# A change to a kernel

A Trainium2 kernel in raw Bass. Each change is traced through the code before it is run; then its result is given, and at the end why.

## The inputs

From the reference program:

~~~python
D_MODEL = 1024
BATCH = 1
SEQ = 512
DEPTH = 2
DEC_BATCH = 1
DEC_SEQ = 32
PAST_LEN = 256
CHUNK = 64
Q_BLOCK = 128
EPS = 1e-6
POOL_GROUPS = 4
POOL_GROUP_DIM = 64
POOL_WIDTH = POOL_GROUPS * POOL_GROUP_DIM
POOL_WINDOWS = (2, 4, 8, 16)
POOL_HIST = 15
MLA_HEADS = 8
MLA_Q_LORA = 256
MLA_KV_LORA = 128
MLA_NOPE = 64
MLA_ROPE = 32
MLA_V = 64
MLA_QK = MLA_NOPE + MLA_ROPE
ROPE_THETA = 10000.0
SB_HEADS = 4
SB_HEAD_DIM = 64
SB_WIDTH = SB_HEADS * SB_HEAD_DIM
N_BRANCH = 3
IN_SPLITS = (POOL_WIDTH, MLA_Q_LORA, MLA_KV_LORA, MLA_ROPE, SB_WIDTH, SB_WIDTH, SB_WIDTH, N_BRANCH * D_MODEL)
IN_COLS = POOL_WIDTH + MLA_Q_LORA + MLA_KV_LORA + MLA_ROPE + 3 * SB_WIDTH + N_BRANCH * D_MODEL
N_GROUPS = 4
EXPERTS_PER_GROUP = 4
N_EXPERTS = N_GROUPS * EXPERTS_PER_GROUP
TOP_K = 2
D_EXPERT = 256
kernel_name = "hybrid_streaming_encoder_step"
~~~

The reference program's inputs, by name, type and shape:

~~~text
x_prompt: float32 [1, 512, 1024]
x_sample: float32 [1, 32, 1024]
cache_mla_latent: float32 [2, 1, 256, 128]
cache_mla_krope: float32 [2, 1, 256, 32]
cache_sb_k: float32 [2, 1, 256, 4, 64]
cache_sb_v: float32 [2, 1, 256, 4, 64]
state_pool: float32 [2, 1, 15, 256]
g_mix_norm: float32 [2, 1024]
w_in: float32 [2, 1024, 4512]
w_pool_lin: float32 [2, 4, 64, 64]
pool_scale: float32 [2, 256]
g_q_lora: float32 [2, 256]
w_uq: float32 [2, 256, 768]
g_kv_lora: float32 [2, 128]
w_ukv: float32 [2, 128, 1024]
g_qk_q: float32 [2, 96]
g_qk_k: float32 [2, 96]
w_br_pool: float32 [2, 256, 1024]
w_br_mla: float32 [2, 512, 1024]
w_br_sb: float32 [2, 256, 1024]
w_out: float32 [2, 1024, 1024]
g_ffn_norm: float32 [2, 1024]
w_router_group: float32 [2, 1024, 4]
b_router_group: float32 [2, 4]
w_router_expert: float32 [2, 1024, 16]
b_router_expert: float32 [2, 16]
w_exp_gate: float32 [2, 16, 1024, 256]
w_exp_up: float32 [2, 16, 1024, 256]
w_exp_down: float32 [2, 16, 256, 1024]
~~~

## The kernel

This version passes the check below. Parts that the changes do not touch are left out, as marked.

~~~python
from contextlib import ExitStack
import numpy as np
import concourse.bass as bass
from concourse import mybir
F32 = mybir.dt.float32
F32R = mybir.dt.float32r
BF16 = mybir.dt.bfloat16
FP16 = mybir.dt.float16
I32 = mybir.dt.int32
U32 = mybir.dt.uint32
ALU = mybir.AluOpType
ACT = mybir.ActivationFunctionType
# ... lines 13 to 15 left out
P = 128
D = 1024
DC = D // P
SEQ, DEC, PAST = 512, 32, 256
T = SEQ + DEC
HALF = T // 2
DEPTH = 2
EPS = 1e-6
TM = [128, 128, 128, 128, 32]
TO = [0, 128, 256, 384, 512]
MID = [4, 0, 1, 2, 3]
NTILE = len(TM)
KM = TM + [128, 128]
KO = TO + [544, 672]
NKT = len(KM)
KEYS = SEQ + DEC + PAST
# ... lines 32 to 36 left out
HEADS, NOPE, VD, QK = 8, 64, 64, 96
# ... lines 38 to 41 left out
RING = 4
# ... lines 43 to 98 left out
def at(sem_per, layer, n):
    return layer * sem_per[1] + (n + sem_per[2])
def hybrid_streaming_encoder(nc, A, out):
    ctx = ExitStack()
    with ctx:
        def sb(name, shape, dt=F32):
            return ctx.enter_context(nc.sbuf_tensor(name, shape, dt))
        def dram(name, shape, dt=F32):
            return nc.dram_tensor(name, shape, dt, kind="Internal").ap()
        def sem(name, per=0, start=0):
            return (ctx.enter_context(nc.semaphore(name)), per, start)
        con = sb("con", [P, NCONST])
        lat = sb("lat", [P, NKT, KV_LORA])
        krt = sb("krt", [P, NKT, ROPE])
        small = sb("small", [P, 160])
        nmax = sb("nmax", [P, 6])
        kss = sb("kss", [P, 2, HEADS])
        gk_bc = sb("gk_bc", [P, KV_LORA])
        bias_bc = sb("bias_bc", [P, 20])
        hist = sb("hist", [16, POOL_W])
        wpl = sb("wpl", [P, 2, P])
        wrt = sb("wrt", [P, DC, 32])
        pool_out = sb("pool_out", [16, 4 * P])
        ones_b = sb("ones_b", [P, P], BF16)
        stri_b = sb("stri_b", [P, P], BF16)
        tok_h = sb("tok_h", [P, NTILE], FP16)
        oh_b = sb("oh_b", [P, 96], BF16)
        tok_w = sb("tok_w", [P, 2, NTILE, 4], FP16)
        ident_h = sb("ident_h", [P, P], FP16)
# ... lines 128 to 134 stand in the diff
        shapes = {
            "x_ybr": [P, DC, T],
            "xn": [P, DC, T],
            "qt_ht": [P, DC, T],
            "big": [P, 8 * KEYS + 272],
            "ksv": [P, NKT, 2 * SBW],
            "wr": [P, RING, CHUNK],
            "qs": [P, 2, T],
            "kst": [P, 3 * T],
            "cqT": [P, 2, T],
            "lT": [P, KEYS],
# ... lines 146 to 148 left out
        with ExitStack() as plain:
            (x_ybr, xn, qt_ht, big, ksv, wr, qs, kst_, cqT, lT, vv, work) = (
                plain.enter_context(nc.sbuf_tensor(name, shape, F32)) for name, shape in shapes.items())
        def overlay(shapes, suffix="", dt=F32):
            with ExitStack() as plain:
                return {name: plain.enter_context(nc.sbuf_tensor(name + suffix, shape, dt)) for name, shape in shapes.items()}
# ... lines 155 to 172 left out
        enter_shapes = {"pad_a": [P, 31504], "w_one": [P, 2048], "pad_b": [P, 1760], "rows_lo": [P, DC, T]}
# ... lines 174 to 176 left out
        x_r, xn_r, qt_r, big_r, ksv_r, wr_r, qs_r, kst_r, cqT_r, lT_r, vv_r, work_r = (
            sb(f"{name}_r", shape, F32R) for name, shape in shapes.items())
        ybr = x_ybr
        qT = qt_ht
        kst = kst_[:, 0:2 * KEYS].rearrange("p (m n) -> p m n", m=2)
# ... lines 182 to 186 left out
        yp = work[:, 4200:4200 + 2 * T].rearrange("p (m n) -> p m n", m=2)
        kT = big[:, 0:8 * KEYS].rearrange("p (h n) -> p h n", h=HEADS)
        sq = work[:, 0:2 * 768].rearrange("p (s n) -> p s n", s=2)
        rope_t = work[:, 6144:6144 + 512].rearrange("p (a n) -> p a n", a=4)
# ... lines 191 to 196 stand in the diff
        aa = [wr_all[:, i * SBC:(i + 1) * SBC] for i in range(3)]
        pr = work[:, 0:1536].rearrange("p (s n) -> p s n", s=3)
        pt = work[:, 1536:5632].rearrange("p (s j n) -> p s j n", s=2, j=4)
        pt_s = work[:, 5632:6400].rearrange("p (g n) -> p g n", g=2)
        sums_s = nmax[:, 4:6]
        ybr_lo = x_r
# ... lines 203 to 209 left out
        vv_tail = [vv_a[:, 16 * VP:16 * VP + HEADS * VD], x_ybr[:, 4, 0:SEQ], x_ybr[:, 5, 0:SEQ]]
        vv_rows = vv_r[:, :, :].rearrange("p t n -> p (t n)")
        ybr_hi = [work_r[:, 6064:6064 + T], big_r[:, 5952:5952 + T]] + [vv_rows[:, i * T:i * T + T] for i in range(6)]
        ksv_rows, ksv_flat = (w[:, :, :].rearrange("p t n -> p (t n)") for w in (ksv, ksv_r))
        token_parts = {
# ... lines 215 to 218 left out
            "T1": [(xn[:, 0:4, HALF:T], by_half(big_r[:, 1088:2176]), xn_r[:, 0:4, HALF:T])],
            "T3": [(by_half(ksv_rows[:, 1088:2176]), by_half(big_r[:, 2176:3264]), by_half(ksv_flat[:, 1088:2176]))],
            "T4": [(by_half(ksv_rows[:, 2176:3264]), by_half(big_r[:, 3776:4864]), by_half(ksv_flat[:, 2176:3264]))],
            "B22": [(xn[:, 4:8, HALF:T], by_half(big_r[:, 4864:5952]), xn_r[:, 4:8, HALF:T])],
# ... lines 223 to 226 left out
        unit_hi = {name: by_block(ap) for name, ap in (
            ("A11", gm_r[:, 3440:3952]), ("A12", gm_r[:, 3952:4464]), ("S2", big_r[:, 3264:3776]), ("S1", work_r[:, 4016:4528]),
            ("S3", work_r[:, 4528:5040]), ("A22", work_r[:, 5040:5552]), ("S4", work_r[:, 5552:6064]))}
# ... lines 230 to 233 left out
        kept_sums = {name: work[:, HALF * i:HALF * i + HALF] for i, name in enumerate(("a", "u2", "u3"))}
        sg = work[:, 816:816 + 2 * T].rearrange("p (f n) -> p f n", f=2)
        tmp = work[:, 1904:1904 + T]
        brw_hi = [by_block(work_r[:, 2992 + 512 * f:2992 + 512 * f + 512]) for f in range(2)]
# ... lines 238 to 240 left out
        hT_hi = big_r[:, 0:DC * T].rearrange("p (k n) -> p k n", k=DC)
        h_pair = moe_r["yo_a"][:, 0:512].rearrange("p (k n) -> p k n", k=DC)
        hT_lo = qt_r
        rows_hi, rows_lo = qt_r, enter_r["rows_lo"]
        w_one = enter_r["w_one"]
        x_pair = cqT_r[:, :, :].rearrange("p m n -> p (m n)")[:, 416:928].rearrange("p (k n) -> p k n", k=DC)
        shifted_q = work[0:DEC, 6144:6560]
        pw_hi = [work_r[:, 0:2048], w_one[:, 0:1664], work_r[:, 2048:4096], work_r[:, 4096:6144], work_r[:, 0:2048], work_r[:, 2048:4096]]
# ... lines 249 to 284 left out
        G_MIX, G_FFN, G_PS, G_QL, G_Q, G_K, G_EPS = 0, 8, 16, 18, 20, 21, 22
        gains = small
# ... lines 287 to 292 left out
        ps = ctx.enter_context(nc.psum_tensor("ps", [P, 8, 512], F32))
# ... lines 294 to 312 left out
        def cut(n, *shape):
            nonlocal at_
            ap = rt[:, at_:at_ + n]
# ... lines 316 to 326 left out
        beats = rt[:, at_:at_ + 400].rearrange("p (g i j) -> p g i j", g=5 * NTILE, i=4)
# ... lines 328 to 334 left out
        w_in_ = [sem(f"w_loaded{s}", 96 if s == 3 else 96 + 4 * 32) for s in range(RING)]
# ... lines 336 to 346 left out
        spill = sem("spill", 16 + 16 * NTILE)
        masks_then_x = sem("masks_then_x", 32 + 16)
# ... lines 349 to 351 left out
        qs_ev = sem("qs_ev", 2)
        u_ev = sem("u_ev", 6)
        lss_rdy = sem("lss_rdy", 10)
        lrs_ln = sem("lrs_ln", 2)
# ... lines 356 to 363 stand in the diff
        h_tr = sem("h_tr", 2)
        h_ev = sem("h_ev", 1)
        yp_rdy = sem("yp_rdy", 1)
        pl_mm = sem("pl_mm", 2)
# ... lines 368 to 370 left out
        kq_mm = sem("kq_mm", 12)
# ... lines 372 to 393 left out
        pt_mm = sem("pt_mm", NU)
        pt_ev = sem("pt_ev", NU - HEADS)
        pt_act = sem("pt_act", HEADS)
        pr_nrm = sem("pr_nrm", 2)
# ... lines 398 to 404 stand in the diff
        sp_hi = sem("sp_hi", len(SPLITS))
        sp_lo = sem("sp_lo", len(SPLITS))
        g_hi = sem("g_hi", 7 * NMIX)
        g_lo = sem("g_lo", 7 * NMIX)
# ... lines 409 to 490 left out
        def f32(ap):
            return ap.bitcast(F32)
# ... lines 493 to 512 left out
        def _(sp):
            starts(sp, outs)
            def first_cols(l, c):
# ... lines 516 to 518 left out
                for k in (0, 2):
                    sp.dma_start(w[:, k:k + 2], src[:, k0 + k:k0 + k + 2]).then_inc(w_in_[c][0], 16)
# ... lines 521 to 523 left out
            def small_loads(l):
                def layer(name):
                    return row(A[name], l)
                with nc.allow_non_contiguous_dma(reason="gains are a few hundred elements"):
                    n_small = 0
                    def load(dst, src):
                        nonlocal n_small
                        n_small += 1
                        sp.dma_start(dst, src).then_inc(smalls[0], 16)
# ... lines 533 to 554 left out
            for l in range(DEPTH):
                used = [(tk_mm, 5), (tk_mm, 5), (tk_mm, 10), (tk_mm, 10), (cm_mm, 2), (cm_mm, 4), (kq_mm, 7), (kq_mm, 12)]
                def mat(name):
                    return row(A[name], l)
                def chunk(c, base, pieces, extra=None):
                    s = c % RING
                    if RING <= c < 8:
                        sp.wait_ge(used[c - RING][0][0], at(used[c - RING][0], l, used[c - RING][1]))
                        stand(sp)
                    for dst, src in pieces:
                        sp.dma_start(dst, src).then_inc(w_in_[s][0], 16)
                def cols(c, name, lo, n):
                    s = c % RING
# ... lines 568 to 578 left out
                sp.dma_start(xres_d, moe["x_keep"][:, :]).then_inc(spill[0], 16)
# ... lines 580 to 582 left out
                chunk(6, 0, [(ukv_w[:, 512 * a:512 * a + 512], ukv[:, 512 * a:512 * a + 512]) for a in range(2)])
                uq = row(A["w_uq"], l).rearrange("o (k p) n -> p (o k) n", p=P)
                chunk(7, 0, [(uq_w[:, 768 * a:768 * a + 768], uq[:, a]) for a in range(2)])
                sp.wait_ge(lat_n[0], at(lat_n, l, 5))
# ... lines 587 to 592 left out
                sp.wait_ge(add_k[0], at(add_k, l, 1))
# ... lines 594 to 599 left out
                for nm, c in (("pool_p", 0), ("pool_s", 256)):
                    sp.dma_start(row(out[nm], l).rearrange("o b t c -> (o b t) c"),
                                 pool_out[1:16, c:c + 256]).then_inc(outs[0], 16)
                sp.wait_ge(tp_mm[0], at(tp_mm, l, 10))
# ... lines 604 to 609 stand in the diff
                for i in range(NMIX):
                    dp, b = divmod(i, 3)
                    nm, k0, k1 = (("w_br_pool", 0, 2), ("w_br_mla", 2, 6), ("w_br_sb", 6, 8))[b]
                    if b == 0:
                        sp.wait_ge(kq_mm[0], at(kq_mm, l, 12))
# ... lines 615 to 619 left out
                    sp.dma_start(w[:, 0:4], src[:, 0:4]).then_inc(w_in_[b][0], 16)
                    sp.dma_start(w[:, 4:8], src[:, 4:8]).then_inc(w_in_[b][0], 16)
# ... lines 622 to 626 left out
                for c in range(4):
                    sp.wait_ge(mix_mm[0], at(mix_mm, l, by_pe(9 + c, "S4") if c < 3 else by_pe(NMIX - 1, "br0")))
                    stand(sp)
                    for k in (0, 2):
                        sp.dma_start(wr[:, c, :].rearrange("p (k n) -> p k n", k=4)[:, k:k + 2],
                                     mat("w_out").rearrange("o (k p) n -> p (o k) n", p=P)[:, 4 * (c % 2) + k:4 * (c % 2) + k + 2, 512 * (c // 2):512 * (c // 2) + 512]
                                     ).then_inc(w_in_[c][0], 16)
                sp.wait_ge(mix_mm[0], at(mix_mm, l, by_pe(NMIX - 1, "br0")))
                stand(sp)
                sp.wait_ge(spill[0], at(spill, l, 16))
# ... lines 637 to 645 left out
                for p, t in enumerate(MID):
                    sp.wait_ge(fn_x[0], at(fn_x, l, p + 1))
                    sp.dma_start(xrow_d[TO[t]:TO[t] + TM[t], :], xrow[t][0:TM[t], :]).then_inc(spill[0], 16)
# ... lines 649 to 653 left out
                sp.wait_ge(spill[0], at(spill, l, 16 + 16 * NTILE))
# ... lines 655 to 710 left out
        def _(pool):
# ... lines 712 to 715 left out
            for l in range(DEPTH):
# ... lines 717 to 727 left out
                def difference(dst, a, b, count, op=ALU.subtract):
                    nc.gpsimd.tensor_tensor(dst, a, b, op).then_inc(made[0], 1)
# ... lines 730 to 739 left out
                for i in range(NMIX):
                    dp, b = divmod(i, 3)
                    g, w = gate_raw[b], unit_raw[b]
                    pool.wait_ge(w_in_[b][0], at(w_in_[b], l, 96 + 32 * dp))
# ... lines 744 to 759 left out
                pool.wait_ge(spill[0], at(spill, l, 16 + 16 * NTILE))
# ... lines 761 to 798 left out
        def _(pe):
            mm = nc.tensor.matmul
            def bank(b, n=512, m=P, lo=0):
                return ps[0:m, b, lo:lo + n]
# ... lines 803 to 812 left out
            def combined(l, i, t, banks_, shares=()):
# ... lines 814 to 816 left out
                for a in range(2):
                    dst = bank(banks_[t] + a, 512, m)
# ... lines 819 to 834 left out
            for l in range(DEPTH):
                def loaded(c):
                    s, n = c % RING, c // RING
                    pe.wait_ge(w_in_[s][0], at(w_in_[s], l, 32 * (n + 1) if c < 8 else w_in_[s][1]))
                    return s
# ... lines 840 to 855 left out
                def project(g, t, j, between=None):
# ... lines 857 to 873 left out
                    for h in range(2):
                        pe.wait_ge(pw_high[0], at(pw_high, l, 2 * j + h + 1))
# ... lines 876 to 907 left out
                pe.wait_ge(add_k[0], at(add_k, l, 1))
# ... lines 909 to 914 left out
                for c in (4, 5):
                    w_hi, w_lo = (w.rearrange("p (k n) -> p k n", k=DC) for w in (pw_hi[c], wr_r[:, c % RING, :]))
# ... lines 917 to 919 left out
                    for m in range(2):
                        b = 2 * ((c - 4) * 2 + m)
                        q = slice(P * m, P * m + P)
# ... lines 923 to 929 left out
                def group(src, tiles):
                    nonlocal g
                    if g >= 6:
                        pe.wait_ge(tp_ev[0], at(tp_ev, l, g - 5))
# ... lines 934 to 943 left out
                pe.wait_ge(lat_n[0], at(lat_n, l, 5))
# ... lines 945 to 950 left out
                pe.wait_ge(yp_rdy[0], at(yp_rdy, l, 1))
                pe.wait_ge(h_ev[0], at(h_ev, l, 1))
                for m in range(2):
                    ins = nc.tensor.transpose(bank(7, P, 16, P * m), u[:, m, UP + SEQ - 16:UP + SEQ], ident)
# ... lines 955 to 960 stand in the diff
                    ins.then_inc(pl_mm[0], 1)
                pe.wait_ge(pl_ev[0], at(pl_ev, l, 2))
                pe.wait_ge(po_ev[0], at(po_ev, l, 1))
                def kq_half(n, h):
# ... lines 965 to 979 stand in the diff
                        pe.wait_ge(kq_raw[0], at(kq_raw, l, n))
                    elif n:
                        pe.wait_ge(kq_cp[0], at(kq_cp, l, n))
                    kq_half(n, 1 - n % 2).then_inc(kq_mm[0], 1)
# ... lines 984 to 997 left out
                def z_products(h):
# ... lines 999 to 1005 left out
                    for lo, kt_, q0, nq in SB_BLOCKS:
                        mm(zcol(h, lo, nq), kst[pb:pb + 64, t, KO[kt_]:KO[kt_] + P], qs[pb:pb + 64, t, q0:q0 + nq],
                           start=(lo in (0, 512, 1024)), stop=True, skip_group_check=True)
                    for lo, kt_ in SB_SAMPLE:
                        mm(zcol(h, lo, DEC), kst[pb:pb + 64, t, KO[kt_]:KO[kt_] + P], qs[pb:pb + 64, t, SEQ:T],
# ... lines 1011 to 1132 left out
                def values(k):
# ... lines 1134 to 1139 left out
                    if h is None:
                        for j in (1, 2, 0):
                            m = P if j else DEC
                            for a in range(HEADS):
                                pb, g, c, q = 64 * (a % 2), a // 4, VD * a, P * j + DEC * (a % 4)
                                dst = ps[pb:pb + 64, 6 + k % 2, DEC * (a // 2):DEC * (a // 2) + DEC]
# ... lines 1146 to 1154 left out
                def product(i, name):
# ... lines 1156 to 1169 left out
                    for k, (x_hi, x_lo) in enumerate(moving):
                        hi, lo = unit_hi[name][:, k, :], unit_lo[i % 3][name][:, k, :]
# ... lines 1172 to 1427 left out
        def _(act):
# ... lines 1429 to 1437 left out
            for l in range(DEPTH):
                def rms(p, t, src, junk, ss, r_, x_s, sq_s, ln_s, rs_s):
# ... lines 1440 to 1443 left out
                    f(r_[0:m, t:t + 1], ss[0:m, t:t + 1], ACT.Ln, bias=eps[0:m], scale=1.0 / D).then_inc(ln_s[0], 1)
                    act.wait_ge(ln_s[0], at(ln_s, l, p + 1))
                    f(r_[0:m, t:t + 1], r_[0:m, t:t + 1], ACT.Exp, scale=-0.5).then_inc(rs_s[0], 1)
                act.wait_ge(outs[0], at(outs, l, 0))
                def chunk_high(c, l=l):
                    n = 4 * PAIR_COLS[c // 2] if c < 4 else 2048
                    act.wait_ge(w_in_[c % RING][0], at(w_in_[c % RING], l, 32 * (c // RING + 1)))
                    f(pw_hi[c][:, 0:n], wr[:, c % RING, 0:n], ACT.Copy).then_inc(pw_high[0], 1)
                def turned_high(t):
# ... lines 1453 to 1457 left out
                    f(rows_hi[:, :, TO[t]:TO[t] + m].rearrange("p (b k) n -> p b k n", b=2),
                      ps[:, 6:8, :].rearrange("p b (k n) -> p b k n", k=4)[:, :, :, 0:m], ACT.Copy).then_inc(pr_high[0], 1)
                def projected(g, t, j):
# ... lines 1461 to 1463 left out
                    if t == 4:
                        f(ksv[0:m, t, :] if j else shifted_q, ps[m:2 * m, g % 6, 0:PAIR_COLS[j]], ACT.Copy).then_inc(tk_ev[0], 1)
                        if j == 0:
                            act.wait_ge(add_q[0], at(add_q, l, 1))
                            for i, (lo, w) in enumerate(((0, Q_LORA), (Q_LORA, KV_LORA))):
                                f(shifted_q[:, lo:lo + w], toka[0:m, t, lo:lo + w], ACT.Square, accum_out=lss[0:m, 5 * i + t:5 * i + t + 1]).then_inc(lss_rdy[0], 1)
                        return
                    if j:
                        f(ksv[0:m, t, :], src, ACT.Copy).then_inc(tk_ev[0], 1)
                    else:
                        if l:
                            act.wait_ge(x_in[0], at(x_in, l, (2, 3, 3, 4, 4)[t]))
                        for i, (lo, w) in enumerate(((0, Q_LORA), (Q_LORA, KV_LORA))):
                            f(toka[0:m, t, lo:lo + w], src[:, lo:lo + w], ACT.Square, accum_out=lss[0:m, 5 * i + t:5 * i + t + 1]).then_inc(lss_rdy[0], 1)
                        act.wait_ge(lss_rdy[0], at(lss_rdy, l, 2 * t + 2))
                        f(toka[0:m, t, :], src, ACT.Copy).then_inc(tk_ev[0], 1)
# ... lines 1480 to 1482 left out
                if l == 0:
                    act.wait_ge(made_once[0], 1)
                    f(gain_mix.rearrange("p (b n) -> p b n", b=2), ps[:, 0:2, :], ACT.Copy).then_inc(gain_in[0], 16)
# ... lines 1486 to 1506 left out
                f(lrs[:, 0:5], lss[:, 0:5], ACT.Ln, bias=eps, scale=1.0 / Q_LORA).then_inc(lrs_ln[0], 1)
                f(lrs[:, 5:10], lss[:, 5:10], ACT.Ln, bias=eps, scale=1.0 / KV_LORA).then_inc(lrs_ln[0], 1)
                act.wait_ge(lrs_ln[0], at(lrs_ln, l, 2))
                f(lrs[:, :], lrs[:, :], ACT.Exp, scale=-0.5).then_inc(lrs_rdy[0], 1)
                act.wait_ge(x_in[0], at(x_in, l, NTILE))
                for t in range(NTILE):
                    projected(NTILE + t, t, 1)
                    if t == 2:
# ... lines 1515 to 1534 stand in the diff
                        f(dst[:, lo:hi], ps[:, g % 6, 0:hi - lo], ACT.Copy, **kw_).then_inc(tp_ev[0], 1)
# ... lines 1536 to 1542 stand in the diff
                def kq_rstd(n):
                    m = KM[n] if n < 7 else TM[n - 7]
                    act.wait_ge(kq_ss[0], at(kq_ss, l, n + 1))
                    f(kss[0:m, n % 2], kss[0:m, n % 2], ACT.Ln, bias=eps[0:m], scale=1.0 / QK).then_inc(kq_ln[0], 1)
                    act.wait_ge(kq_ln[0], at(kq_ln, l, n + 1))
                    f(kss[0:m, n % 2], kss[0:m, n % 2], ACT.Exp, scale=-0.5).then_inc(kq_rs[0], 1)
                def kq_evac(n):
                    act.wait_ge(kq_tp[0], at(kq_tp, l, n + 1))
                    if n < 7:
                        dst, m, gain = kT[0:QK, :, KO[n]:KO[n] + KM[n]], KM[n], gains[0:QK, G_K:G_K + 1]
                    else:
                        dst, m, gain = qT[0:QK, :, TO[n - 7]:TO[n - 7] + TM[n - 7]], TM[n - 7], gains[0:QK, G_Q:G_Q + 1]
                    f(dst, ps[0:QK, 6:8, :].rearrange("p b (h n) -> p (b h) n", h=4)[:, :, 0:m], ACT.Copy, scale=gain).then_inc(kq_ev[0], 1)
                act.wait_ge(gpre[0], at(gpre, l, 1))
                act.wait_ge(kr_n[0], at(kr_n, l, 1))
                def kq_copy(n):
                    m = KM[n] if n < 7 else TM[n - 7]
                    act.wait_ge(kq_mm[0], at(kq_mm, l, n + 1))
                    if n >= 3:
                        act.wait_ge(kq_tp[0], at(kq_tp, l, n - 2))
                    if n < 7:
                        f(kw[0:m, n % 3, :].rearrange("p (h n) -> p h n", h=HEADS)[:, :, 0:NOPE],
                          ps[0:m, n % 2:n % 2 + 2, :].rearrange("p b (h n) -> p (b h) n", h=4)[:, :, 0:NOPE], ACT.Copy).then_inc(kq_cp[0], 1)
                    else:
                        f(kw[0:m, n % 3, :].rearrange("p (b n) -> p b n", b=2), ps[0:m, n % 2:n % 2 + 2, 0:384], ACT.Copy).then_inc(kq_cp[0], 1)
# ... lines 1568 to 1577 left out
                def z_exp(h):
                    act.wait_ge(z_act[0], at(z_act, l, 3 * h + 1))
                    f(sp_[h % 2], sp_[h % 2], ACT.Exp, scale=-1.0).then_inc(z_act[0], 1)
# ... lines 1581 to 1586 left out
                def sb_out(h):
                    act.wait_ge(sv_mm[0], at(sv_mm, l, h + 1))
                    f(ybr[:, 6 + h // 2, 0:SEQ], ps[:, 7, :], ACT.Copy).then_inc(sv_ev[0], 1)
                    f(ybr[:, 6 + h // 2, SEQ:T], ps[:, 6, 0:DEC], ACT.Copy).then_inc(sv_ev[0], 1)
                def token_high(name):
                    if name in TOKEN_SUMS:
                        act.wait_ge(made[0], at(made, l, sum_no(name)))
                    for src, hi, _ in token_parts[name]:
                        ins = f(hi, src, ACT.Copy)
                    ins.then_inc(sp_hi[0], 1)
                def unit_high(i, name):
                    if name[0] == "S":
                        act.wait_ge(made[0], at(made, l, sum_no(name, i)))
                    else:
                        act.wait_ge(w_in_[i % 3][0], at(w_in_[i % 3], l, 96 + 32 * (i // 3)))
                    if i:
                        act.wait_ge(mix_mm[0], at(mix_mm, l, by_pe(i - 1, name)))
                    f(unit_hi[name], unit_raw[i % 3][name], ACT.Copy).then_inc(g_hi[0], 1)
                def branch_high(i, f_):
# ... lines 1606 to 1609 left out
                    f(brw_hi[f_][:, 0:k1 - k0, :], brw_raw[f_][:, k0:k1, :], ACT.Copy).then_inc(b_hi[0], 1)
                def keep_sum(i, name):
                    act.wait_ge(mix_mm[0], at(mix_mm, l, by_pe(i, {"a": "A11", "u2": "S2", "u3": "S3"}[name])))
                    f(kept_sums[name], ps[:, 0, 0:HALF], ACT.Copy).then_inc(mix_cp[0], 1)
                def gate(i, name):
                    dst = sg[:, int(name[1]) - 1, HALF * (int(name[2]) - 1):HALF * int(name[2])]
                    if name == "C21":
                        act.wait_ge(mix_mm[0], at(mix_mm, l, by_pe(i, "A22")))
                        f(dst, ps[:, 0, 0:HALF], ACT.Sigmoid).then_inc(mix_cp[0], 1)
                    else:
                        act.wait_ge(mix_dv[0], at(mix_dv, l, by_vector(i, name)))
                        f(dst, dst, ACT.Sigmoid).then_inc(mix_cp[0], 1)
# ... lines 1622 to 1687 left out
                def weights_out(n):
# ... lines 1689 to 1692 left out
                    f(pt[:, k % 2, 0:t + 1, P * t:P * t + P], ps[:, 4 + n % 2, :].rearrange("p (j n) -> p j n", j=4)[:, 0:t + 1, :], ACT.Copy).then_inc(pt_act[0], 1)
                def denominators(k, half):
                    h = MLA_GROUPS[k]
                    q, d = 64 * (h % 2), 64 - 64 * (h % 2)
                    dst = ybr[q:q + 64, 2 + h // 2, 0:SEQ]
                    if half == 0:
                        act.wait_ge(pv_mm[0], at(pv_mm, l, k + 1))
                        f(dst, ps[d:d + 64, 6 + k % 2, :], ACT.Ln).then_inc(den[0], 1)
                    else:
                        act.wait_ge(den[0], at(den, l, 2 * h + 1))
                        f(dst, dst, ACT.Exp, scale=-1.0).then_inc(den[0], 1)
# ... lines 1704 to 1738 left out
                def out_high(h, k):
                    c = 2 * h + k // 4
                    act.wait_ge(w_in_[c][0], at(w_in_[c], l, w_in_[c][1]))
                    if h == 0:
                        act.wait_ge(mix_mm[0], at(mix_mm, l, by_pe(NMIX - 1, ("S2", "S2", "S3", "S3", "A22", "A22", "A22", "S4")[k])))
                    f(wo_high[h][k], wo_raw[h][k], ACT.Copy).then_inc(wo_hi[0], 1)
                def h_high(k):
                    act.wait_ge(mix_dv[0], at(mix_dv, l, by_vector(3 * (k // 2) + 2, f"h{k % 2}")))
                    act.wait_ge(mix_mm[0], at(mix_mm, l, by_pe(NMIX - 1, ("S2", "S1", "S3", "A22")[k // 2])))
                    f(hT_hi[:, k, :], hT[:, k, :], ACT.Copy).then_inc(h_hi[0], 1)
# ... lines 1749 to 1822 left out
                f(h_pair[:, :, 0:DEC], f32(hT_hi[:, :, SEQ:T]), ACT.Copy).then_inc(h_two[0], 1)
                f(h_pair[:, :, DEC:2 * DEC], f32(hT_lo[:, :, SEQ:T]), ACT.Copy).then_inc(h_two[0], 1)
                for k in range(DC):
                    out_high(1, k)
                def weights_high(n, s, i, use, halves_):
# ... lines 1828 to 1830 left out
                    for h in halves_:
                        f(gu_high[s][h], gu_w[i][:, :, 4 * h:4 * h + 4, :].rearrange("p m k n -> p k m n"), ACT.Copy).then_inc(gu_up[0], 1)
                def turned_mid(p, n=2):
# ... lines 1834 to 1838 left out
                    f(xnT[p % 2][:, 0:4 * n, 0:m].rearrange("p (b k) n -> p b k n", b=n),
                      ps[:, b:b + n, :].rearrange("p b (k n) -> p b k n", k=4)[:, :, :, 0:m], ACT.Copy).then_inc(fn_ev[0], 1)
                def logits_out(p):
# ... lines 1842 to 1844 left out
                    f(lg_parts[p % 2], lg_bank(p), ACT.Copy).then_inc(lg_ev[0], 1)
                act.wait_ge(wo_half[0], at(wo_half, l, NTILE))
                f(h_rest[0], ps[DEC:2 * DEC, 4, :], ACT.Copy).then_inc(h_two[0], 1)
                for p, t in enumerate(MID):
                    if p == 0:
                        act.wait_ge(wo_mm[0], at(wo_mm, l, 1))
                        f(h_rest[1], ps[DEC:2 * DEC, 5, :], ACT.Copy).then_inc(h_two[0], 1)
# ... lines 1852 to 1866 left out
                def rows_high(n, s):
# ... lines 1868 to 1870 left out
                    f(xg_hi[s].rearrange("p (b k) n -> p b k n", b=2), ps[:, 0:2, :].rearrange("p b (k n) -> p b k n", k=4), ACT.Copy).then_inc(xg_up[0], 1)
# ... lines 1872 to 1874 left out
                def rows_done(n, s):
                    act.wait_ge(dn_mm[0], at(dn_mm, l, n + 1))
                    act.wait_ge(ys_wr[s][0], at(ys_wr[s], l, (n - s) * 8 - (0 if isinstance(n, int) else 16)))
                    f(yo[s].rearrange("p (b n) -> p b n", b=2), ps[:, 4 + 2 * s:6 + 2 * s, :], ACT.Copy).then_inc(yo_ev[0], 1)
                    act.wait_ge(yo_ev[0], at(yo_ev, l, n + (1 if isinstance(n, int) else -1)))
                    act.dma_start(row_tiles[bass.ds(n, 1)].rearrange("o p n -> p (o n)"), yo[s]).then_inc(ys_wr[s][0], 16)
                def places_out():
                    act.wait_ge(cmb_mm[0], at(cmb_mm, l, 1))
                    f(place[:, :, 0:SEQ], ps[:, 0:2, :], ACT.Copy)
                    f(place[:, :, SEQ:T], ps[:, 4, 0:2 * DEC].rearrange("p (i n) -> p i n", i=2), ACT.Copy).then_inc(y_hi[0], 1)
                def rows_up(i, halves_):
                    act.wait_ge(dn_mm[0], at(dn_mm, l, TAIL + i + 1))
                    act.wait_ge(ys_wr[i][0], at(ys_wr[i], l, 16 * (TAIL // 2)))
                    for a in halves_:
                        n = len(halves_)
                        f(y_high[i][:, 1024 // n * a:1024 // n * (a + 1)].rearrange("p (b n) -> p b n", b=2 // n),
                          ps[:, 4 + 2 * i + a:4 + 2 * i + a + 2 // n, :], ACT.Copy, scale=w_slot[:, i:i + 1]).then_inc(y_hi[0], 1)
# ... lines 1892 to 1935 left out
        def _(dve):
# ... lines 1937 to 1983 left out
            for l in range(DEPTH):
# ... lines 1985 to 1990 left out
                def tt(o_, a, b, op):
                    return v_.tensor_tensor(o_, a, b, op)
                def scaled(p, t, dst, gain, r_, rs_s, x_s):
                    m = TM[t]
                    dve.wait_ge(rs_s[0], at(rs_s, l, p + 1))
                    dst, src, gain = (ap[0:m, :] for ap in (dst, xres[t], gain))
                    v_.scalar_tensor_tensor(out=dst, in0=src, scalar=r_[0:m, t:t + 1], in1=gain, op0=ALU.mult, op1=ALU.mult).then_inc(x_s[0], 1)
                dve.wait_ge(outs[0], at(outs, l, 0))
                def chunk_low(c, l=l):
                    n = 4 * PAIR_COLS[c // 2] if c < 4 else 2048
                    dve.wait_ge(pw_high[0], at(pw_high, l, c + 1))
                    tt(wr_r[:, c % RING, 0:n], wr[:, c % RING, 0:n], f32(pw_hi[c][:, 0:n]), ALU.subtract).then_inc(pw_low[0], 1)
                def turned_low(t):
# ... lines 2004 to 2009 left out
                    tt(rows_lo[:, :, TO[t]:TO[t] + m].rearrange("p (b k) n -> p b k n", b=2),
                       ps[:, 6:8, :].rearrange("p b (k n) -> p b k n", k=4)[:, :, :, 0:m],
                       f32(rows_hi[:, :, TO[t]:TO[t] + m]).rearrange("p (b k) n -> p b k n", b=2), ALU.subtract).then_inc(pr_low[0], 1)
# ... lines 2013 to 2041 left out
                tt(toka[0:DEC, 4, :], ps[0:DEC, 4, 0:PAIR_COLS[0]], shifted_q, ALU.add).then_inc(add_q[0], 1)
# ... lines 2043 to 2054 left out
                v_.tensor_scalar(gains[0:QK, G_Q:G_Q + 1], gains[0:QK, G_Q:G_Q + 1], QK ** -0.5, None, ALU.mult).then_inc(gpre[0], 1)
                v_.memset(u[:, :, 0:16], 0.0).then_inc(gpre[0], 1)
                tt(wrt[:, :, 0:20], wrt[:, :, 0:20], gains[:, G_FFN:G_FFN + DC].unsqueeze(2).to_broadcast([P, DC, 20]), ALU.mult).then_inc(gpre[0], 1)
                dve.wait_ge(lrs_rdy[0], at(lrs_rdy, l, 1))
                for t in range(NTILE):
                    m = TM[t]
                    v_.tensor_scalar(toka[0:m, t, 0:256], toka[0:m, t, 0:256], lrs[0:m, t:t + 1], None, ALU.mult).then_inc(cq_n[0], 1)
                    v_.scalar_tensor_tensor(out=lat[0:m, t, :], in0=toka[0:m, t, 256:384], scalar=lrs[0:m, 5 + t:6 + t],
                                            in1=gk_bc[0:m, :], op0=ALU.mult, op1=ALU.mult).then_inc(lat_n[0], 1)
# ... lines 2064 to 2069 left out
                tt(krt[:, 0:5, 0:HR], rk[:, 0], rk[:, 1], ALU.subtract)
                tt(krt[:, 0:5, HR:ROPE], rk[:, 2], rk[:, 3], ALU.add).then_inc(kr_n[0], 1)
                chunk_low(4)
                dve.wait_ge(tk_ev[0], at(tk_ev, l, 10))
                tt(ksv[0:DEC, 4, :], ksv[0:DEC, 4, :], ps[0:DEC, 3, :], ALU.add).then_inc(add_k[0], 1)
# ... lines 2075 to 2080 stand in the diff
                N = UW
                link(tt(sa[:, :, 1:N], u[:, :, 1:N], u[:, :, 0:N - 1], ALU.add))
                tt(sb_[64:128, 0, 3:N], sa[64:128, 0, 3:N], sa[64:128, 0, 1:N - 2], ALU.add)
                link(tt(sb_[:, 1, 3:N], sa[:, 1, 3:N], sa[:, 1, 1:N - 2], ALU.add))
                link(tt(sa[:, 1, 7:N], sb_[:, 1, 7:N], sb_[:, 1, 3:N - 4], ALU.add))
                link(tt(sb_[64:128, 1, 15:N], sa[64:128, 1, 15:N], sa[64:128, 1, 7:N - 8], ALU.add))
                for g, w in enumerate(WINDOWS):
                    q, m, s_ = 64 * (g % 2), g // 2, (sa, sb_)[g % 2]
                    for lo, n, dst in ((UP + 16, SEQ - 16, 16), (US, DEC, SEQ)):
                        v_.scalar_tensor_tensor(out=yp[q:q + 64, m, dst:dst + n], in0=s_[q:q + 64, m, lo:lo + n], scalar=1.0 / w,
                                                in1=u[q:q + 64, m, lo:lo + n], op0=ALU.mult, op1=ALU.subtract)
# ... lines 2092 to 2097 stand in the diff
                    dve.wait_ge(kq_rs[0], at(kq_rs, l, n + 1))
                    tt(k3, k3, kss[0:m, n % 2].unsqueeze(2).to_broadcast([m, HEADS, QK]), ALU.mult).then_inc(kq_n[0], 1)
                dve.wait_ge(gpre[0], at(gpre, l, 1))
                dve.wait_ge(kr_n[0], at(kr_n, l, 1))
                dve.wait_ge(h_tr[0], at(h_tr, l, 2))
                dve.wait_ge(xn_rdy[0], at(xn_rdy, l, DC))
                dve.wait_ge(spill[0], at(spill, l, 16))
# ... lines 2105 to 2117 left out
                def query_rope(n):
# ... lines 2119 to 2129 left out
                    tt(x1, r[:, 0], r[:, 1], ALU.subtract)
# ... lines 2131 to 2135 left out
                def token_low(name):
# ... lines 2137 to 2140 left out
                    for src, hi, lo in token_parts[name]:
                        ins = tt(lo, src, f32(hi), ALU.subtract)
                    ins.then_inc(sp_lo[0], 1)
                def unit_low(i, name):
# ... lines 2145 to 2148 left out
                    tt(unit_lo[i % 3][name], unit_raw[i % 3][name], f32(unit_hi[name]), ALU.subtract).then_inc(g_lo[0], 1)
                def branch_low(i, f):
                    k0, k1 = BR_K[i % 3]
                    dve.wait_ge(b_hi[0], at(b_hi, l, 2 * i + 2 - f))
                    tt(brw_lo[f][:, k0:k1, :], brw_raw[f][:, k0:k1, :], f32(brw_hi[f][:, 0:k1 - k0, :]), ALU.subtract).then_inc(b_lo[0], 1)
                def gate_sum(i, name):
                    dst = sg[:, int(name[1]) - 1, HALF * (int(name[2]) - 1):HALF * int(name[2])]
# ... lines 2156 to 2160 left out
                    tt(dst, ps[:, b, 0:HALF], kept_sums[other], ALU.add).then_inc(mix_dv[0], 1)
# ... lines 2162 to 2182 left out
                def softplus_low(h):
                    dve.wait_ge(sp_rdy[0], at(sp_rdy, l, 2 * h + 1))
                    tt(sp_low[h % 2], sp_[h % 2], f32(sp_high[h % 3]), ALU.subtract).then_inc(sp_rdy[0], 1)
# ... lines 2186 to 2252 left out
                def normalise(k):
                    h = MLA_GROUPS[k]
                    if h is None:
                        dve.wait_ge(pv_mm[0], at(pv_mm, l, k + 1))
                        v_.tensor_copy(ybr[:, 2:6, SEQ:T], ps[:, 6 + k % 2, 0:4 * DEC].rearrange("p (k n) -> p k n", k=4)).then_inc(o_nrm[0], 1)
                    else:
                        dve.wait_ge(den[0], at(den, l, 2 * h + 2))
                        q = 64 * (h % 2)
                        dst = ybr[q:q + 64, 2 + h // 2, 0:SEQ]
                        tt(dst, ps[q:q + 64, 6 + k % 2, :], dst, ALU.mult).then_inc(o_nrm[0], 1)
# ... lines 2263 to 2288 left out
                def out_low(h, k):
                    dve.wait_ge(wo_hi[0], at(wo_hi, l, DC * h + k + 1))
                    tt(wo_low[h][k], wo_raw[h][k], f32(wo_high[h][k]), ALU.subtract).then_inc(wo_lo[0], 1)
                def h_low(k):
                    dve.wait_ge(h_hi[0], at(h_hi, l, k + 1))
                    tt(hT_lo[:, k, :], hT[:, k, :], f32(hT_hi[:, k, :]), ALU.subtract).then_inc(h_lo[0], 1)
# ... lines 2295 to 2400 left out
                def weights_low(n, s, i, halves_):
                    for h in halves_:
                        dve.wait_ge(gu_up[0], at(gu_up, l, n * 2 + (h + 1)))
                        tt(gu_low[i][:, :, 4 * h:4 * h + 4, :], gu_w[i][:, :, 4 * h:4 * h + 4, :],
                           f32(gu_high[s][h]).rearrange("p k m n -> p m k n"), ALU.subtract).then_inc(gu_dn[0], 1)
# ... lines 2406 to 2440 left out
                def logit_differences():
                    link(v_.tensor_reduce(r_mx, by_tile(r_lg)[:, :, 0, :], AX, ALU.max))
                    tt(r_eg, by_tile(r_lg)[:, :, 0, :], r_mx.unsqueeze(2).to_broadcast([P, NTILE, 4]), ALU.subtract).then_inc(rt_e[0], 1)
# ... lines 2444 to 2517 left out
                def rows_down(i, halves_):
                    n = len(halves_)
                    for a in halves_:
                        dve.wait_ge(y_hi[0], at(y_hi, l, 2 + 2 * i if n == 1 else 3 + a))
                        cols_ = slice(1024 // n * a, 1024 // n * (a + 1))
# ... lines 2523 to 2526 left out
                def rows_low(n, s):
                    dve.wait_ge(xg_up[0], at(xg_up, l, n + 1))
                    tt(xg_lo[s].rearrange("p (b k) n -> p b k n", b=2), ps[:, 0:2, :].rearrange("p b (k n) -> p b k n", k=4),
                       f32(xg_hi[s]).rearrange("p (b k) n -> p b k n", b=2), ALU.subtract).then_inc(xg_dn[0], 1)
# ... lines 2531 to 2687 left out
~~~

## The check

Each version is built for the chip and then run in the instruction-level simulator with its race detector on. The run must end, and the outputs must be finite and agree with the reference within bounds. A version can fail by a data race, a semaphore race, a deadlock, NaN or inf, wrong values, a read of memory that it has not written, or a refusal by the build. The simulator fills memory that was never written with NaN and refuses most reads of bytes that still belong to an earlier tile. The race detector takes semaphore waits and drains, with what follows from them, as order. Queue order serves between TensorE's matmuls and transposes, except in the row-tile case below; on another engine it does not order a compute instruction's write after an earlier compute instruction's read, whatever the distance. It also counts as data races, when nothing orders them, two engines on one PSUM bank and 32-partition quadrant, reads included; two matmuls from different row tiles of one tiling mode into one bank and quadrant; and two Pool instructions in which different Q7 cores both read or both write the same 16 partitions, the cores being counted from each operand's start partition. A wait on an engine's compute instruction covers its earlier compute instructions. Most reads of SBUF or PSUM bytes last written under another tensor's name are refused, padding included.

## Change 1, to the kernel above

~~~diff
--- before.py
+++ after.py
@@ -128,7 +128,9 @@
         sums_r = sb("sums_r", [P, 2, P], F32R)
         ident_b = sb("ident_b", [P, P], BF16)
         late_b = sb("late_b", [P, P], BF16)
-        rt = sb("rt", [P, 1252 + 80])
+        with ExitStack() as plain:
+            rt = plain.enter_context(nc.sbuf_tensor("rt", [P, 1252 + 80], F32))
+        rt_r = sb("rt_r", [P, 1252 + 80], F32R)
         ints = sb("ints", [P, SPARE + 1], I32)
         row_of = sb("row_of", [P, NE + 2], I32)
         slots = sb("slots", [P, 2 * NTILE], I32)
@@ -191,6 +193,12 @@
         kw = work[:, 2048:2048 + 3 * HEADS * QK].rearrange("p (s n) -> p s n", s=3)
         wr_all, wr_all_r = (w[:, :, :].rearrange("p s n -> p (s n)") for w in (wr, wr_r))
         ukv_w, uq_w = wr_all[:, 5632:6656], wr_all[:, 6656:8192]
+        ukv_lo, uq_lo = wr_all_r[:, 5632:6656], wr_all_r[:, 6656:8192]
+        ukv_hi = rt_r[:, 0:1024]
+        y_flat = x_r[:, :, :].rearrange("p k n -> p (k n)")
+        uq_hi = [[y_flat[:, 2 * T + 384 * h:2 * T + 384 * h + 384] for h in range(2)], [work_r[:, 1536:1920], work_r[:, 5728:6112]]]
+        lT_hi = qt_r[:, :, :].rearrange("p k n -> p (k n)")[:, 0:KEYS]
+        cqT_hi = x_r[:, 6:8, :]
         sp_ = [work[:, 4352:4352 + SBC], wr_all[:, 3 * SBC:4 * SBC]]
         sp_low = [work_r[:, 4352:4352 + SBC], wr_all_r[:, 3 * SBC:4 * SBC]]
         sp_high = [wr_all_r[:, i * SBC:(i + 1) * SBC] for i in range(3)]
@@ -356,8 +364,8 @@
         lrs_rdy = sem("lrs_rdy", 1)
         gpre = sem("gpre", 3)
         cq_n = sem("cq_n", 5)
-        add_q = sem("lat_n", 7)
-        lat_n, add_k = (add_q[0], 7, 1), (add_q[0], 7, 6)
+        add_q = sem("lat_n", 15)
+        lat_n, add_k, kq_lo = (add_q[0], 15, 1), (add_q[0], 15, 6), (add_q[0], 15, 7)
         kr_n = sem("kr_n", 1)
         tp_mm = sem("tp_mm", 10)
         tp_ev = sem("tp_ev", 10)
@@ -398,7 +406,7 @@
         pv_mm = sem("pv_mm", HEADS + 1)
         den = sem("den", 2 * HEADS)
         o_nrm = sem("o_nrm", HEADS + 1)
-        pw_high = sem("pw_high", 6)
+        pw_high = sem("pw_high", 8)
         pw_low = sem("pw_low", 6)
         pr_high = sem("pr_high", NTILE)
         pr_low = sem("pr_low", NTILE)
@@ -604,6 +612,7 @@
                 sp.wait_ge(xn_rdy[0], at(xn_rdy, l, DC))
                 stand(sp)
                 sp.dma_start(kT[QK:QK + MR, :, :].rearrange("p h n -> p (h n)"), A["late_keys"]).then_inc(masks_then_x[0], 16)
+                sp.wait_ge(kq_mm[0], at(kq_mm, l, 7))
                 sp.dma_start(qT[QK:QK + MR, :, :].rearrange("p h n -> p (h n)"), A["early_queries"]).then_inc(masks_then_x[0], 16)
                 sp.wait_ge(sv_mm[0], at(sv_mm, l, SBH))
                 stand(sp)
@@ -955,6 +964,7 @@
                     ins = nc.tensor.transpose(bank(7, P, 16, 256 + P * m), u[:, m, US + DEC - 16:US + DEC], ident)
                 ins.then_inc(h_tr[0], 1)
                 pe.wait_ge(tp_ev[0], at(tp_ev, l, 10))
+                pe.wait_ge(kq_lo[0], at(kq_lo, l, 8))
                 for m in range(2):
                     for h in range(2):
                         ins = mm(bank(2 * m + h, HALF), wpl[:, m, :], yp[:, m, h * HALF:(h + 1) * HALF], start=True, stop=True)
@@ -965,15 +975,18 @@
                     b = n % 2 + h
                     if n < 7:
                         m = KM[n]
-                        return mm(bank(b, 512, m), lT[:, KO[n]:KO[n] + m], ukv_w[:, 512 * h:512 * h + 512], start=True, stop=True)
+                        own, cols_ = slice(KO[n], KO[n] + m), slice(512 * h, 512 * h + 512)
+                        mm(bank(b, 512, m), lT_hi[:, own], ukv_hi[:, cols_], start=True, stop=False)
+                        mm(bank(b, 512, m), lT_hi[:, own], ukv_lo[:, cols_], start=False, stop=False)
+                        return mm(bank(b, 512, m), lT_r[:, own], ukv_hi[:, cols_], start=False, stop=True)
                     t, m = n - 7, TM[n - 7]
                     for k in range(2):
-                        ins = mm(bank(b, 384, m), cqT[:, k, TO[t]:TO[t] + m],
-                                 uq_w[:, 768 * k + 384 * h:768 * k + 384 * h + 384], start=(k == 0), stop=(k == 1))
+                        own = slice(TO[t], TO[t] + m)
+                        mm(bank(b, 384, m), cqT_hi[:, k, own], uq_hi[k][h], start=(k == 0), stop=False)
+                        mm(bank(b, 384, m), cqT_hi[:, k, own], uq_lo[:, 768 * k + 384 * h:768 * k + 384 * h + 384], start=False, stop=False)
+                        ins = mm(bank(b, 384, m), cqT_r[:, k, own], uq_hi[k][h], start=False, stop=(k == 1))
                     return ins
                 def kq_first(n):
-                    if n in (0, 7):
-                        loaded(6 + n // 7)
                     kq_half(n, n % 2)
                 def kq_second(n):
                     if 1 <= n < 8:
@@ -1515,20 +1528,32 @@
                         chunk_high(4)
                 act.wait_ge(tk_mm[0], at(tk_mm, l, 2 * NTILE))
                 chunk_high(5)
+                def lora_high(c):
+                    act.wait_ge(w_in_[c % RING][0], at(w_in_[c % RING], l, 64))
+                    if c == 6:
+                        f(ukv_hi, ukv_w, ACT.Copy).then_inc(pw_high[0], 1)
+                    else:
+                        f(y_flat[:, 2 * T:2 * T + 768], uq_w[:, 0:768], ACT.Copy)
+                        f(uq_hi[1][0], uq_w[:, 768:1152], ACT.Copy)
+                        f(uq_hi[1][1], uq_w[:, 1152:1536], ACT.Copy).then_inc(pw_high[0], 1)
+                act.wait_ge(spill[0], at(spill, l, 16))
                 for m in range(2):
+                    if m:
+                        lora_high(6)
                     act.wait_ge(cm_mm[0], at(cm_mm, l, m + 1))
                     b = (0, 2)[m]
                     f(u[:, m, UP:UP + HALF], ps[:, b, 0:HALF], ACT.Copy).then_inc(u_ev[0], 1)
                     f(u[:, m, UP + HALF:UP + SEQ], ps[:, b + 1, 0:SEQ - HALF], ACT.Copy).then_inc(u_ev[0], 1)
                     f(u[:, m, US:US + DEC], ps[:, b + 1, SEQ - HALF:HALF], ACT.Copy).then_inc(u_ev[0], 1)
+                lora_high(7)
                 for m in range(2):
                     act.wait_ge(cm_mm[0], at(cm_mm, l, m + 3))
                     f(halves(qs[:, m, :]), banks(4 + 2 * m), ACT.Copy, scale=0.125).then_inc(qs_ev[0], 1)
                 act.wait_ge(smalls[0], at(smalls, l, 304))
                 g = 0
                 act.wait_ge(xn_rdy[0], at(xn_rdy, l, DC))
-                for dst, scale in ([(kst[:, m], None) for m in range(2)] + [(lT[:, :], None)]
-                                   + [(cqT[:, m], gains[:, G_QL + m:G_QL + m + 1]) for m in range(2)]):
+                for dst, scale in ([(kst[:, m], None) for m in range(2)] + [(lT_hi, None)]
+                                   + [(cqT_hi[:, m], gains[:, G_QL + m:G_QL + m + 1]) for m in range(2)]):
                     for lo, hi in ((0, SEQ), (SEQ, T if scale is not None else KEYS)):
                         act.wait_ge(tp_mm[0], at(tp_mm, l, g + 1))
                         kw_ = {} if scale is None else {"scale": scale}
@@ -1536,7 +1561,6 @@
                         g += 1
                 act.wait_ge(h_tr[0], at(h_tr, l, 2))
                 f(pool_out[:, :], ps[0:16, 7, :], ACT.Copy).then_inc(po_ev[0], 1)
-                act.wait_ge(spill[0], at(spill, l, 16))
                 for m in range(2):
                     act.wait_ge(pl_mm[0], at(pl_mm, l, m + 1))
                     f(halves(ybr[:, m, :]), banks(2 * m), ACT.Copy, scale=gains[:, G_PS + m:G_PS + m + 1]).then_inc(pl_ev[0], 1)
@@ -2075,6 +2099,8 @@
                 chunk_low(5)
                 dve.wait_ge(h_tr[0], at(h_tr, l, 1))
                 v_.tensor_copy(u[:, :, US - 16:US], ps[:, 7, 0:32].rearrange("p (m n) -> p m n", m=2)).then_inc(h_ev[0], 1)
+                dve.wait_ge(pw_high[0], at(pw_high, l, 7))
+                tt(ukv_lo, ukv_w, f32(ukv_hi), ALU.subtract).then_inc(kq_lo[0], 1)
                 dve.wait_ge(u_ev[0], at(u_ev, l, 6))
                 dve.wait_ge(h_ev[0], at(h_ev, l, 1))
                 dve.wait_ge(gpre[0], at(gpre, l, 2))
@@ -2092,6 +2118,18 @@
                     tt(yp[q:q + 64, m, 0:16], s_[q:q + 64, m, UP:UP + 16], invc[q:q + 64, m, :], ALU.mult)
                 link(v_.memset(small[:, 44:45], 0.0))
                 tt(yp[:, :, 0:16], yp[:, :, 0:16], u[:, :, UP:UP + 16], ALU.subtract).then_inc(yp_rdy[0], 1)
+                dve.wait_ge(pw_high[0], at(pw_high, l, 8))
+                tt(uq_lo[:, 0:768], uq_w[:, 0:768], f32(y_flat[:, 2 * T:2 * T + 768]), ALU.subtract)
+                tt(uq_lo[:, 768:1152], uq_w[:, 768:1152], f32(uq_hi[1][0]), ALU.subtract)
+                tt(uq_lo[:, 1152:1536], uq_w[:, 1152:1536], f32(uq_hi[1][1]), ALU.subtract).then_inc(kq_lo[0], 1)
+                for i, (lo, hi) in enumerate(((0, SEQ), (SEQ, KEYS))):
+                    dve.wait_ge(tp_ev[0], at(tp_ev, l, 5 + i))
+                    tt(lT_r[:, lo:hi], ps[:, 4 + i, 0:hi - lo], f32(lT_hi[:, lo:hi]), ALU.subtract).then_inc(kq_lo[0], 1)
+                for m in range(2):
+                    for i, (lo, hi) in enumerate(((0, SEQ), (SEQ, T))):
+                        dve.wait_ge(tp_ev[0], at(tp_ev, l, 7 + 2 * m + i))
+                        v_.scalar_tensor_tensor(out=cqT_r[:, m, lo:hi], in0=ps[:, 2 * m + i, 0:hi - lo], scalar=gains[:, G_QL + m:G_QL + m + 1],
+                                                in1=f32(cqT_hi[:, m, lo:hi]), op0=ALU.mult, op1=ALU.subtract).then_inc(kq_lo[0], 1)
                 def kq_scale(n):
                     m = KM[n] if n < 7 else TM[n - 7]
                     k3 = kw[0:m, n % 3, :].rearrange("p (h n) -> p h n", h=HEADS)
~~~

### Trace

1. Hunks in order.
   - `rt` becomes a plain tensor released at once, and `rt_r` (F32R) takes the same size after it.
   - New views: `ukv_lo`/`uq_lo` on `wr_all_r`, `ukv_hi` on `rt_r` 0:1024, `uq_hi` on `x_r` flat 1088:1856 and `work_r` 1536:1920, 5728:6112, `lT_hi` on `qt_r` flat 0:800, `cqT_hi` on `x_r` rows 6 and 7.
   - Semaphore `lat_n` goes from 7 to 15 a layer, with `kq_lo` at offset 7. `pw_high` goes from 6 to 8.
   - SP waits for `kq_mm` 7 before the `early_queries` DMA.
   - PE waits for `kq_lo` 8 before the pool products. `kq_half` becomes three products each, and the `loaded` calls go.
   - ACT gains `lora_high(6)` and `lora_high(7)`, takes the `spill` wait earlier, and evacuates into `lT_hi`/`cqT_hi`.
   - DVE gains eight `kq_lo` increments: ukv 1, uq 1, lT 2, cqT 4.

2. Does the `lat_n` arithmetic hold? The DVE order is `add_q` 1, `lat_n` 2 to 6, `add_k` 7, then `kq_lo` 8 to 15. `at(kq_lo, l, 8)` is 15l + 15, and the printed increments number 1 + 1 + 2 + 4 = 8. `at(add_k, l, 1)` is 15l + 7, and `tt(ksv[0:DEC, 4, :]...)` precedes the first `kq_lo`. One engine increments, in one order, so no wait can be met by a different increment.

3. `pw_high`: ACT increments for chunks 0 to 5, then `lora_high(6)` gives 7 and `lora_high(7)` gives 8. DVE waits for 7 before `ukv_lo` and 8 before `uq_lo`. Both agree, and layer 1 begins at 8.

4. The removed `loaded(6 + n // 7)` was PE's wait on the weight DMAs. ACT now waits `w_in_[c % RING]` at 64: chunk 2 gives 32 and chunk 6 another 32, likewise 3 and 7. PE gets the order through `pw_high`, DVE and `kq_lo`. Later increments on those semaphores follow SP's `kq_mm` 12 wait, so the new waiter is ordered before them.

5. Can ACT's earlier waits deadlock? `lora_high(6)` sits before the second `cm_mm` evacuation. SP issues the spill DMA, then chunk 6 after `tk_mm` 10. `tk_mm` 10 is already met, since ACT waited `at(tk_mm, l, 2 * NTILE)`. Lines 580 to 582 on SP are left out. In the printed lines nothing on SP before chunk 7 waits for ACT's `u_ev`, so the cycle does not close.

6. DVE: it waits `h_tr` 1, then `pw_high` 7, which ACT reached before the last `u_ev`. It then waits `pw_high` 8 and `tp_ev` 5 to 10. ACT's `tp_ev` needs `tp_mm`. PE issues all ten groups before the `h_tr` transposes of `u` and blocks on `kq_lo` only afterwards. No circle.

7. PSUM. Groups run g0 to g9 in bank `g % 6`: lT is g4, g5 in banks 4, 5; cqT is g6 to g9 in banks 0 to 3. DVE reads `ps[:, 4 + i]` after `tp_ev` 5 + i, and `ps[:, 2 * m + i]` after 7 + 2m + i. These match, and each comes after ACT's read of the same bank, so the pair cannot collide. PE next writes banks 0 to 3 in the pool products, behind `kq_lo` 8. That wait is what keeps PE off banks DVE still reads; the PSUM page of the Trainium skill makes such an overlap an error even at disjoint columns.

8. Accumulation: `kq_half(n, h)` uses bank n % 2 + h. For n = 0 the halves take banks 0 and 1; for n = 1, 2 and 1; for n = 11, again 2 and 1. Within a bank the group is start, middle, stop with no other group between; queries run six products over k. The first clears the bits, as the PSUM page asks. Widths are 512 and 384, inside a bank.

9. Operand legality: every new matmul operand is F32R (`qt_r`, `rt_r`, `wr_r`, `lT_r`, `x_r`, `cqT_r`, `work_r`), each written under that name by an ACT copy or DVE subtraction. DVE's `scalar_tensor_tensor` has one PSUM input, one SBUF input and a pointer scalar, which the PSUM page permits. Values: hi is the rounded ps times gain, lo is ps times gain minus hi; only lo times lo is dropped.

10. `lT_hi` lies on `rows_hi`. Its first write follows `tp_mm` 5, and PE's column products reading `rows_hi` precede the groups. DVE's reads of it in `turned_low` precede those products. `early_queries` writes partitions from QK on over columns 0:800, hence the wait for `kq_mm` 7, which covers tiles n = 0 to 6. ACT's `kq_evac(7)` waits `kq_tp` 8, whose PE transpose follows the seventh tile's products. Before `kq_mm` 7 nothing printed needs what SP issues later.

11. `lT_r`: in the overlay, `rows_lo` begins at 31504 + 2048 + 1760 = 35312. Summing x, xn, qt, big, ksv, wr, qs, kst, cqT with a 2048-wide ring gives 35312 as the start of lT too. DVE's write comes after `tp_ev` 5, hence after PE's last read of `rows_lo`.

12. `x_r`: does anything still read x? `spill` 16 is now awaited before `lora_high(7)` and the `cqT_hi` writes. Earlier engine reads of x reach ACT through xn, PE and `cm_mm`. Columns 1088:1856 lie in rows 2 and 3; `vv_tail` uses rows 4 and 5. Rows 2 and 3 are rewritten by `denominators` after score products that need qT. Rows 6 and 7 are rewritten by `sb_out` after `sv_mm`. The place of the first `sv_mm` in PE's queue is left out; its output is in banks 6 and 7, which `kq_evac` also reads, so it probably follows the query tiles.

13. `work_r`: 1536:1920 lies in `pw_hi[4]`, whose readers end by `cm_mm` 2, awaited before `lora_high(7)`. 5728:6112 lies in `pw_hi[3]`, finished by `tk_mm` 10. `sq` ends at 1536, `kw` spans 2048:4352, `yp` spans 4200:5288, `rope_t` starts at 6144. Three SB query-block banks plus samples make SBC 512 + 384 + 256 + 128 + 96 = 1376, if full causal blocks are used, so `sp_[0]` would end at 5728. The places of `sa`, `sb_`, `u` and `toka` are left out.

14. `rt_r`: columns 0:1024 share bytes with routing scratch. At layer 1 ACT's write follows layer 0's routing through x. Whether any part of `rt` is filled once before the layer loop, such as the 96 unused rows of tile 4's logits read by `r_mx`, stands in lines left out. If so, a later read under `rt` of such bytes in columns 0:1024, not first rewritten under `rt`, would be refused. Nothing printed shows such a fill.

15. In-place `ukv_lo` over `ukv_w`: same bytes, same order, after ACT's copy; `uq_lo` likewise in three pieces matching 768, 384 and 384. SBUF use does not grow, since `rt_r` takes the released place.

16. Weighing: no fault follows from the printed lines. The riskiest new access is DVE's read of banks 0 to 3 before the pool products, closed by `pe.wait_ge(kq_lo[0], at(kq_lo, l, 8))`. The leftover risk is the hidden use of `rt` and the left-out places of `sa` and `sb_`. The forecast is a pass.

Verdict before the run: it passes the check (chance of passing: 71 in 100).

### Result

The version passed the check. It also gave the right result on a Trainium2 chip.

## Why change 1 passed

A near version failed with a data race:

~~~text
RaceCondition: Single-core race (core 0)
WRITE(qt_ht) without proper synchronization with prior op READ(qt_ht_r) which is DVE instruction #84, but this WRITE is only synchronized with DVE instructions through #80. The current op is SDMA packets on HWDGE queue of SP (qSPDynamicHW) engines 0,1,2,3 (#49 on engine 0).
Prior Instruction I-13944 : DVE TensorTensor wait:S[tp_ev]>=5 out=[dt.float32r@lT_r_set:[[800, 128], [1, 512]]] in=[dt.float32@ps_set+2048:[[4096, 128], [1, 512]], dt.float32@qt_ht_r_set:[[4352, 128], [1, 512]]] op=AluOpType.subtract  update:S[lat_n]++1
[cut]
~~~

From that version to this one:

~~~diff
--- before.py
+++ after.py
@@ -613,4 +613,5 @@
                 stand(sp)
                 sp.dma_start(kT[QK:QK + MR, :, :].rearrange("p h n -> p (h n)"), A["late_keys"]).then_inc(masks_then_x[0], 16)
+                sp.wait_ge(kq_mm[0], at(kq_mm, l, 7))
                 sp.dma_start(qT[QK:QK + MR, :, :].rearrange("p h n -> p (h n)"), A["early_queries"]).then_inc(masks_then_x[0], 16)
                 sp.wait_ge(sv_mm[0], at(sv_mm, l, SBH))
~~~

The easiest place to break is the storage reused by `lT_hi`. It occupies columns 0:800 of `qt_r`, the bytes that SP's `early_queries` DMA overwrites on partitions from `QK` up.

Two engines read `lT_hi` first. DVE computes `tt(lT_r[:, lo:hi], ps[:, 4 + i, 0:hi - lo], f32(lT_hi[:, lo:hi]), ALU.subtract)`, and PE uses it as an operand for tiles 0 to 6.

`sp.wait_ge(kq_mm[0], at(kq_mm, l, 7))` orders both. The seventh increment follows PE's last `lT_hi` product. Every such product comes after `pe.wait_ge(kq_lo[0], at(kq_lo, l, 8))`, so all eight DVE increments are in, the two `lT_r` subtractions (third and fourth) included.

Without that line SP had only its earlier waits, such as `tp_mm` 10, `xn_rdy` and `add_k`, none of which follows those DVE reads. The message says so: DVE #84, I-13944, reads `qt_ht_r` with `tp_ev` at 5 and writes `lT_r`, while the SP DMA is ordered only through DVE #80. The two versions differ only in this wait.

The deciding rule, from the check as stated, is that only semaphore waits, drains and what follows from them order a DMA write after another engine's read. The near version on a chip: not run.

The trace in hindsight. Step 10 decided it, but only partly: it tied `kq_mm` 7 to PE's products and left out DVE's read of `lT_hi`, the pair in the message. Step 7 held the other link, `kq_lo` 8, yet used it only for PSUM banks.

Step 10 is also wrong in "over columns 0:800": the DMA covers all 8 x 544 = 4352 columns, and 0:800 is only the overlap.

Step 6's "PE issues all ten groups before the h_tr transposes" rests on left-out lines; only the last printed `h_tr` increment is visible. Step 12's "probably" and the open points of steps 13 and 14 (`sa`, `sb_`, `u`, `toka`, early fills of `rt`) also rest on unseen lines. The pass settles these for the simulated schedule.

To carry over. When a temporary is laid over a buffer that a DMA later fills, list every engine that reads the temporary and follow the DMA issuer's wait back to each of those reads, not only to the matmuls.
